# A change to a kernel

A Trainium2 kernel in Tile. Each change is traced through the code before it is run; then its result is given, and at the end why.

## The inputs

From the reference program:

~~~python
D_MODEL = 1024
BATCH = 1
SEQ = 1024
DEPTH = 2
N_MIXERS = 4
N_PER_MIXER = tuple((DEPTH - m + N_MIXERS - 1) // N_MIXERS for m in range(N_MIXERS))
PLE_DIM = 256
ROPE_THETA = 10000.0
EPS = 1e-6
Q_BLOCK = 128
D_FF = (-((-8 * D_MODEL) // 3) + 255) // 256 * 256
GLA_HEADS = 4
GLA_DK = D_MODEL // 2
GLA_DV = D_MODEL
GLA_HK = GLA_DK // GLA_HEADS
GLA_HV = GLA_DV // GLA_HEADS
GLA_RANK = 16
GLA_TAU = 16.0
GLA_CHUNK = 64
GLA_IN = 2 * GLA_DK + 2 * GLA_DV + 2 * GLA_RANK
DIFF_HEAD_DIM = 64
DIFF_HEADS = D_MODEL // (2 * DIFF_HEAD_DIM)
DIFF_IN = 3 * D_MODEL
SSD_D_INNER = 2 * D_MODEL
SSD_HEAD_DIM = 64
SSD_HEADS = SSD_D_INNER // SSD_HEAD_DIM
SSD_GROUPS = 8
SSD_STATE = 128
SSD_CONV = 5
SSD_CHUNK = 128
SSD_CONV_DIM = SSD_D_INNER + 2 * SSD_GROUPS * SSD_STATE
SSD_IN = SSD_D_INNER + SSD_CONV_DIM + 2 * SSD_HEADS
DIL_PAIRS = ((128, 1), (512, 4), (2048, 16))
DIL_GROUPS = len(DIL_PAIRS)
DIL_HEADS = 16
DIL_HEAD_DIM = 64
DIL_IN = 3 * DIL_GROUPS * DIL_WIDTH
~~~

The reference program's inputs, by name, type and shape:

~~~text
x: float32 [1, 1024, 1024]
p: float32 [2, 1, 1024, 256]
norm_mix: float32 [2, 1024]
norm_ffn: float32 [2, 1024]
ffn_w_in: float32 [2, 1024, 5632]
ffn_w_out: float32 [2, 2816, 1024]
ple_norm: float32 [2, 1024]
ple_w_gate: float32 [2, 1024, 1024]
ple_w_proj: float32 [2, 256, 1024]
gla_w_in: float32 [1, 1024, 3104]
gla_w_gate_f: float32 [1, 16, 512]
gla_b_gate_f: float32 [1, 512]
gla_w_gate_b: float32 [1, 16, 512]
gla_b_gate_b: float32 [1, 512]
gla_g_out: float32 [1, 256]
gla_w_out: float32 [1, 1024, 1024]
diff_w_in: float32 [1, 1024, 3072]
diff_g_q: float32 [1, 2, 64]
diff_g_k: float32 [1, 2, 64]
diff_lam_q1: float32 [1, 64]
diff_lam_k1: float32 [1, 64]
diff_lam_q2: float32 [1, 64]
diff_lam_k2: float32 [1, 64]
diff_g_sub: float32 [1, 128]
diff_w_out: float32 [1, 1024, 1024]
ssd_w_in: float32 [0, 1024, 6208]
ssd_conv_w: float32 [0, 5, 4096]
ssd_conv_b: float32 [0, 4096]
ssd_dt_bias_f: float32 [0, 32]
ssd_a_log_f: float32 [0, 32]
ssd_dt_bias_b: float32 [0, 32]
ssd_a_log_b: float32 [0, 32]
ssd_d: float32 [0, 32]
ssd_g_norm: float32 [0, 2048]
ssd_w_out: float32 [0, 2048, 1024]
dil_w_in: float32 [0, 1024, 9216]
dil_g_q: float32 [0, 3, 64]
dil_g_k: float32 [0, 3, 64]
dil_w_out: float32 [0, 1024, 1024]
~~~

## The kernel

This version passes the check below. Parts that the changes do not touch are left out, as marked.

~~~python
import itertools
import math
from contextlib import ExitStack
import concourse.bass as bass
import concourse.tile as tile
from concourse import mybir
from concourse._compat import with_exitstack
F32 = mybir.dt.float32
F32R = mybir.dt.float32r
U32 = mybir.dt.uint32
AF = mybir.ActivationFunctionType
ALU = mybir.AluOpType
AX = mybir.AxisListType
PSUM = bass.MemoryType.PSUM
DRAM = bass.MemoryType.DRAM
P = 128
S = 1024
D = 1024
KT = D // P
NT = S // P
DFF = 2816
NJ = DFF // P
NG = NJ // 2
EPS = 1e-6
GH = 4
GDV = 256
CH = 64
NC = S // CH
TAU = 16.0
Q_SCALE = 128 ** -0.5
PACE, PACE_END = 0.67, 0.72
DH = 8
LAMBDA_INIT = 0.8 - 0.6 * math.exp(-0.3)
# ... lines 34 to 40 stand in the diff
"""
def f32(ap):
    return ap.bitcast(F32)
def sl(i, n=P):
    return slice(i * n, (i + 1) * n)
def both(pair, *idx):
    return pair[0][idx], pair[1][idx]
@with_exitstack
def kernel_body(
    ctx: ExitStack,
    tc: tile.TileContext,
    x, p, norm_mix, norm_ffn, ffn_w_in, ffn_w_out, ple_norm, ple_w_gate, ple_w_proj,
    gla_w_in, gla_w_gate_f, gla_b_gate_f, gla_w_gate_b, gla_b_gate_b, gla_g_out, gla_w_out,
    diff_w_in, diff_g_q, diff_g_k, diff_lam_q1, diff_lam_k1, diff_lam_q2, diff_lam_k2,
    diff_g_sub, diff_w_out,
    c_ident, c_mask, c_rope,
    out,
    dbg=None,
):
    nc = tc.nc
    x = x[0]
    out = out[0]
    const = ctx.enter_context(tc.tile_pool(name="const", bufs=1))
    praw = ctx.enter_context(tc.tile_pool(name="praw", bufs=4))
    pw = ctx.enter_context(tc.tile_pool(name="pw", bufs=6))
    ph = ctx.enter_context(tc.tile_pool(name="ph", bufs=8))
    tiny = ctx.enter_context(tc.tile_pool(name="tiny", bufs=4))
    psA = ctx.enter_context(tc.tile_pool(name="psA", bufs=2, space=PSUM))
    psB = ctx.enter_context(tc.tile_pool(name="psB", bufs=4, space=PSUM))
    dram = ctx.enter_context(tc.tile_pool(name="dram", bufs=1, space=DRAM))
    mhalf = const.tile([P, 8], F32, name="mhalf")
    bg = const.tile([P, 2, GH], F32, name="bg")
    rs = const.tile([P, GH, NT], F32, name="rs")
    ls = const.tile([P, 2], F32, name="ls")
    neglam = const.tile([P, 1], F32, name="neglam")
    const.tile([P, 24], F32, name="pad0")
    tiny.tile([P, 8], F32, tag="pad", name="pad1")
    ident = const.tile([P, P], F32, name="ident")
    nc.sync.dma_start(ident, c_ident)
    identr = const.tile([P, P], F32R, name="identr")
    nc.vector.tensor_copy(identr, ident)
    nc.vector.memset(mhalf, -0.5)
    def ptA(name):
        return psA.tile([P, 2, 512], F32, tag="A", name=name)
    def ptB(name):
        return psB.tile([P, 512], F32, tag="B", name=name)
    def ht(name, shape=None):
        return ph.tile([P] + (shape or [D]), F32, tag="h", name=name)
    def rawt(name, shape=None):
        return praw.tile([P] + (shape or [D]), F32, tag="raw", name=name)
    def open_pool(name, side="left"):
        return tc.alloc_tile_pool(name=name, bufs=1, side=side, reuse_waits="tile")
    def hi_lo(src, hi, lo, lo_eng=None):
        nc.scalar.copy(hi, src)
        (lo_eng or nc.vector).tensor_tensor(lo, src, f32(hi), ALU.subtract)
    def load_w(src, shape, name, pair=None, lo_eng=None):
        raw = rawt(name + "_raw", shape)
        nc.sync.dma_start(raw, src)
        pair = pair or tuple(pw.tile([P] + shape, F32R, tag="w", name=f"{name}{i}") for i in range(2))
        hi_lo(raw, pair[0], pair[1], lo_eng or nc.gpsimd)
        return pair
    def w_cols(w, k0, nk, c0, ncol):
        return w[k0 * P:(k0 + nk) * P, c0:c0 + ncol].rearrange("(k p) f -> p k f", p=P)
    def load_cols(w, k0, nk, c0, ncol, name):
        return load_w(w_cols(w, k0, nk, c0, ncol), [nk, ncol], name)
    def block_t(pool, name, bufs=2):
        return pool.tile([P, 4, D], F32R, tag="x", name=name, bufs=bufs)
    def load_wout(w, pools, bufs, name, engs, lead=1):
        wo, raw = [], {}
        for k in range(-1, KT):
            for i in range(0 if k < 0 else k + lead, min(k + lead + 1, KT)):
                raw[i] = rawt(f"{name}{i}_raw")
                nc.sync.dma_start(raw[i], w[sl(i), :])
            if k >= 0:
                if k % 4 == 0:
                    blk = [block_t(pools[k // 4], f"{name}{k}{z}", bufs) for z in range(2)]
                wo.append(both(blk, ALL, k % 4))
                hi_lo(raw.pop(k), *wo[k], engs[k % len(engs)])
            yield wo
    def mm3(ps, lhs, rhs, start, stop, **kw):
# ... lines 121 to 124 left out
    def rstd_of(ss, n, scale, name):
        r = tiny.tile([P, n], F32, tag=f"rstd{n}", name=name)
        nc.gpsimd.tensor_scalar(r, ss, scale, EPS, ALU.mult, ALU.add)
# ... lines 128 to 170 left out
    def gla(hx, hx_pool, gain):
# ... lines 172 to 201 left out
        class W:
            def __init__(self, c0, ncol, name, pool=pw, tag="w", src=w_in, kt=KT):
                self.c0, self.ncol, self.name, self.pool, self.tag, self.src, self.kt = c0, ncol, name, pool, tag, src, kt
                self.nk = min(KT, 1024 // ncol)
                self.raw, self.pair = {}, {}
            def load(self, parts=None):
                for i in parts or self.parts():
                    self.raw[i] = rawt(f"{self.name}_raw{i}", [self.nk, self.ncol])
                    nc.sync.dma_start(self.raw[i], w_cols(self.src, i * self.nk, self.nk, self.c0, self.ncol))
            def split(self, i, eng=nc.gpsimd):
                raw = self.raw.pop(i)
                pools = [(self.pool, self.tag), (self.pool, self.tag) if self.kt == KT else (ph, "h")]
                pair = tuple(z.tile([P, self.nk, self.ncol], F32R, tag=tag, name=f"{self.name}_{i}{j}")
# ... lines 215 to 217 left out
                for c in range(2):
                    eng.tensor_tensor(*(z[:, sl(c, self.nk * self.ncol // 2)] for z in flat), ALU.subtract)
# ... lines 220 to 224 left out
        def trans_proj(w, dst, key, nm):
            t = ht(nm + "T", [2, 512])
# ... lines 227 to 281 left out
        def v_out(h):
            def emit(t, ps):
                v = pool.tile([P, 2, GDV], F32, tag="v", name=f"v{h}_{t}", bufs=7)
# ... lines 285 to 287 left out
        def r_out(h):
            def emit(t, ps):
                r = pool.tile([P, 2, GDV], F32, tag="r", name=f"r{h}_{t}", bufs=2)
# ... lines 291 to 293 left out
        def jobs(names):
            offs = {"q": (0, P), "k": (512, P), "v": (1024, GDV), "r": (2048, GDV)}
            ws = [W(offs[n][0] + h * offs[n][1], offs[n][1], f"w{n}{h}") if n != "p" else
                  W(0, D, "wp0", src=ple_w_proj[0], kt=2) for n, h in names]
# ... lines 298 to 302 left out
            for j, (n, h) in enumerate(names):
# ... lines 304 to 307 left out
                elif n == "p":
# ... lines 309 to 333 left out
            st["end"] = True
        st = {}
# ... lines 336 to 338 left out
        def ga(h, d, half):
            st["gt", h, d, half] = tmp = rawt(f"gt{h}{d}{half}", [2, 512])
            nc.scalar.activation(tmp[:, 0, :], st["gp", h, d, half], AF.Abs, bias=bg[:, d, h:h + 1])
        def gn(h, d, half):
            nc.vector.tensor_scalar(st["gt", h, d, half][:, 1, :], st.pop(("gp", h, d, half)), bg[:, d, h:h + 1], 0.0,
                                    ALU.add, ALU.min)
        def gx(h, d, half):
            tmp = st["gt", h, d, half]
            nc.scalar.activation(tmp[:, 0, :], tmp[:, 0, :], AF.Exp, scale=-1.0)
        def gl(h, d):
            for half in range(2):
                tmp = st["gt", h, d, half]
                nc.scalar.activation(tmp[:, 0, :], tmp[:, 0, :], AF.Ln, bias=1.0)
        def gs(h, d, half, eng=nc.gpsimd):
            tmp = st["gt", h, d, half]
            eng.tensor_tensor(tmp[:, 1, :], tmp[:, 1, :], tmp[:, 0, :], ALU.subtract)
        def gc(h, d, half):
            if (h, d) not in gate:
                gate[h, d] = (ht(f"B{h}_{d}"), pool.tile([P, 4, NT], F32, tag="mid", name=f"mid{h}_{d}", bufs=4))
            Bh, la = gate[h, d][0][:, sl(half, 512)], st.pop(("gt", h, d, half))[:, 1, :]
            f = slice(None, None, 1 - 2 * d)
            nc.vector.tensor_tensor_scan(Bh[:, f], gcon["reset"], la[:, f], 0.0, ALU.mult, ALU.add)
        def gd(h, d):
# ... lines 362 to 364 left out
            mid, end = one(CH - 1 + d), one(P - 1 if d == 0 else 0)
            nc.gpsimd.tensor_scalar(m[:, 0, :], mid, 1.0 / TAU, None, ALU.mult)
            nc.gpsimd.tensor_scalar(m[:, 1, :], mid, -1.0 / TAU, None, ALU.mult)
            nc.gpsimd.tensor_tensor(m[:, 2, :], end, mid, ALU.subtract)
            a, nxt = (slice(0, NT - 1), slice(1, NT))[::1 - 2 * d]
            nc.gpsimd.tensor_tensor(m[:, 2, a], m[:, 2, a], mid[:, nxt], ALU.add)
# ... lines 371 to 441 left out
        def w(x):
# ... lines 443 to 448 left out
            else:
                y = prev(x)
                nc.vector.scalar_tensor_tensor(w_, st["w", y], alpha(y), ps, ALU.mult, ALU.add)
# ... lines 452 to 471 left out
        def oad(x):
            h, d, t = x
            if d == 0:
# ... lines 475 to 478 left out
                else:
                    nc.vector.tensor_tensor(o, ob[:, t, :], ps, ALU.add)
# ... lines 481 to 484 left out
        def og(x):
            h, d, t = x
            if d == 0:
# ... lines 488 to 491 left out
                if t == NT - 1 or h == GH - 1:
                    nc.gpsimd.tensor_scalar(rs[:, h, c], rs[:, h, c], 1.0 / GDV, EPS, ALU.mult, ALU.add)
                    nc.gpsimd.tensor_tensor(rs[:, h, c], rs[:, h, c], mhalf[:, c], op=ALU.pow)
        core = {"e0": lambda x: e(x, 0), "e1": lambda x: e(x, 1), "q": q, "k": k, "hi": hi, "lo": lo, "kup": kup, "kuh": kuh,
                "kul": kul, "vvh": vvh, "vvl": vvl, "sp": sp, "sev": sev, "cp": cp, "ph": ph_, "pl": pl, "up": up, "w": w,
# ... lines 497 to 502 left out
        def split_z():
            wz["pair"] = pair = tuple(pw.tile([P, KT, P], F32R, tag="w", name=f"wz{i}") for i in range(2))
# ... lines 505 to 511 left out
        wv = W(1024, GDV, "wv0", ph, "h")
# ... lines 513 to 515 left out
        def LX(t):
            xs[t] = ht(f"x{t}")
            nc.sync.dma_start(xs[t], x[sl(t), :])
        def GL():
# ... lines 520 to 544 left out
        def QK(n, half):
# ... lines 546 to 549 left out
            if half == 0:
                t = ht(n + "0T", [2, 512])
# ... lines 552 to 568 left out
        order = [
# ... lines 570 to 573 left out
            ("gc00", -12), ("sh", -2), ("oad", -2), ("gc01", -14), ("F", 0), ("gm00", -7), ("ph", -1),
# ... lines 575 to 579 left out
        go, hs, done, wo = {}, [], [], []
        def gate_l(t):
            new = ht if t < 2 else rawt
# ... lines 583 to 592 left out
        tiles = out_tiles(hs, x, wo, gate_l, gate_c, "go")
        calls, tick, LO, LEAD = 0, 0, len(steps), 7
        def core_step(s):
            nonlocal calls, tick
            for name, off in order:
# ... lines 598 to 608 left out
                elif name == "W":
# ... lines 610 to 612 left out
                elif name[0] == "g":
# ... lines 614 to 616 left out
                elif 0 <= i < len(steps):
                    core[name](steps[i])
        start_ops = {
            "LX": LX, "GL": GL, "SQ": SQ, "MU": MU, "TR": TR, "VM": VM, "ZM": ZM,
            "wvL": lambda i: wv.load((i,)), "wqL": wq.load, "wkL": wk.load, "zL": load_z, "wgL": load_gates, "CL": load_consts,
            "wvS": lambda i: wv.split(i), "wvV": lambda i: wv.split(i, nc.vector), "wqS": lambda: wq.split(0),
            "wkS": lambda: wk.split(0), "wqV": lambda: wq.split(0, nc.vector), "wkV": lambda: wk.split(0, nc.vector),
            "zS": split_z, "wgS": split_gates,
# ... lines 625 to 635 left out
                core_step(s)
        pool.release()
        return hs, itertools.chain(done, tiles)
    mid = {}
    def out_tiles(hs, h_dram, wo, load, comp, nm):
        src, pair = {}, {}
        for i in range(NT + 2):
            if i == 0:
                load(0)
            if i + 1 < NT:
                load(i + 1)
            if i < NT:
                hs.append(ht(f"{nm}h{i}"))
                nc.sync.dma_start(hs[i], h_dram[sl(i), :])
            if 1 <= i <= NT:
                pair[i - 1] = tuple(pw.tile([P, KT, P], F32R, tag="w", name=f"{nm}t{i}{j}") for j in range(2))
                transpose_t(src.pop(i - 1), pair[i - 1][0], pair[i - 1][1], f"{nm}t{i - 1}")
            if i < NT:
                src[i] = comp(i)
            if i >= 2:
                t = i - 2
                if (t, -1) in mid:
                    mid[t, -1]()
                for n in range(2):
                    ps = ptA(f"{nm}{t}{n}")[:, 0, :]
                    for k in range(KT):
                        mm3(ps, both(pair[t], ALL, k), both(wo[k], ALL, sl(n, 512)), k == 0, k == KT - 1)
                        if k % 2:
                            yield None
                    nc.vector.tensor_tensor(hs[t][:, sl(n, 512)], hs[t][:, sl(n, 512)], ps, ALU.add)
                    if (t, n) in mid:
                        mid[t, n]()
            yield i - 2
    def ffn(layer, hs, tiles, g, hx_pools, bufs, next_pool, early):
        w_in, w_out = ffn_w_in[layer], ffn_w_out[layer]
        h_mid = dram.tile([S, D], F32, name=f"h_mid{layer}")
        a_dram = dram.tile([8, NG, P, 2, 512], F32, name=f"a_dram{layer}")
        E = mybir.EngineType
        pool = open_pool(f"fx{layer}")
        T = {p: block_t(pool, f"f{layer}T{p}", 4) for p in (1, 2, 7, 6)}
        lo_half, hi_half = sl(0, 512), sl(1, 512)
        st = {}
        def nsq(t):
            nc.sync.dma_start(h_mid[sl(t), :], hs[t])
            if dbg is not None:
                nc.sync.dma_start(dbg[3 * layer, sl(t), :], hs[t])
            junk = pw.tile([P, D], F32, tag="w", name=f"nf{layer}{t}sq")
            ss = tiny.tile([P, 1], F32, tag="ss", name=f"nf{layer}{t}ss")
            nc.scalar.activation(junk, hs[t], AF.Square, accum_out=ss)
            st["r", t] = rstd_of(ss, 1, 1.0 / D, f"nf{layer}{t}r")
            st["xn", t] = junk if t == NT - 1 else hs[t]
        def nmul(t):
            nc.vector.scalar_tensor_tensor(st["xn", t], hs[t], st.pop(("r", t)), g, ALU.mult, ALU.mult)
            hs[t] = st.pop(("xn", t))
        def turn(src, t, i):
            ps = ptB(f"nf{layer}{t}t{i}").rearrange("p (k t) -> p k t", t=P)
            for k in range(4):
                nc.tensor.transpose(ps[:, k, :], src[:, sl(k)], ident)
            return ps
        def put(p, src, t, lo_eng=None):
            c = t // 2
            hi_lo(src.rearrange("p (k t) -> p k t", t=P) if len(src.shape) == 2 else src,
                  T[p][:, :, sl(c)], T[p][:, :, sl(4 + c)], lo_eng)
        def flat(ps):
            return ps.rearrange("p k t -> p (k t)")
        def put_x(t):
            if t % 2 == 0:
                for i, p in enumerate((1, 2)):
                    ps = turn(hs[t][:, sl(i, 512)], t, i)
                    put(p, ps, t)
                    nc.scalar.copy(hs[t][:, sl(i, 512)], flat(ps))
                return
            e, o = hs[t - 1], hs[t]
            a, b = (turn(o[:, sl(i, 512)], t, i) for i in range(2))
            t2 = pw.tile([P, 512], F32, tag="w", name=f"nf{layer}{t}t2")
            nc.scalar.copy(o[:, hi_half], flat(b))
            nc.vector.tensor_tensor(e[:, lo_half], flat(a), e[:, lo_half], ALU.subtract)
            nc.vector.tensor_tensor(o[:, lo_half], o[:, hi_half], flat(a), ALU.subtract)
            nc.vector.tensor_tensor(t2, o[:, hi_half], e[:, lo_half], ALU.subtract)
            nc.gpsimd.tensor_tensor(e[:, hi_half], e[:, hi_half], t2, ALU.subtract)
# ... lines 716 to 724 stand in the diff
            nc.sync.dma_start(r, w_cols(w_in, 4 * i, 4, c0, 256))
        def a_of(u, p):
            r0, r1 = st["raw", u, 0], st["raw", u, 1]
            if p in (5, 6):
# ... lines 729 to 744 stand in the diff
            a12 = a_of(u, 2)
            nc.gpsimd.tensor_tensor(a12, a12, a_of(u, 6), ALU.subtract)
        def split_a(u, p):
            src = a_of(u, p)
            st["a", u, p] = w = pw.tile([P, 2, 4, P], F32R, tag="w", name=f"f{layer}_{u}w{p}")
            hi_lo(src, w[:, 0], w[:, 1])
        def prod(u, p):
            bank = {2: "Z", 5: "Y", 3: "Y"}.get(p, "X")
            if p in (1, 2, 5):
                nm = f"f{layer}_{u}ps{p}"
                st[bank, u] = ptA(nm)[:, 0, :] if p == 1 else ptB(nm)
            ps = st[bank, u]
            w = st.pop(("a", u, p))
            for k in range(4):
                mm3(ps, (w[:, 0, k], w[:, 1, k]), (T[p][:, k, lo_half], T[p][:, k, hi_half]), k == 0 and p in (1, 2, 5), k == 3,
                    skip_group_check=True)
        def evac(u, p):
            u1, u2, u5 = (st["cr"].rearrange("p a (b c) -> p (a b) c", c=512)[:, 3 * (u % 2) + i, :] for i in range(3))
            X, Y, Z = (st.get((b, u)) for b in "XYZ")
            jp = u // 2
            if p in (1, 6, 5):
                nc.scalar.copy(*{1: (u1, X), 6: (u2, X), 5: (u5, Y)}[p])
                if p != 5 or u > 1:
                    return
            if u < 2 and p in (7, 5):
                if p == 7:
                    return
            i, z, part, ps = {2: (0, 0, u1, Z), 7: (1, 1, u5, X), 5: (1, 1, u5, X), 3: (0, 1, u2, Y), 4: (1, 0, None, X)}[p]
            if u % 2 == 0:
                if ("sil", jp, i) not in st:
                    st["sil", jp, i] = ht(f"f{layer}_{jp}sil{i}", [2, 512])
                sil = st["sil", jp, i][:, z, :]
                if part is not None:
                    nc.vector.tensor_tensor(sil, part, ps, ALU.add)
                nc.scalar.activation(sil, ps if part is None else sil, AF.Silu)
            else:
                sil = st["sil", jp, i][:, z, :]
                if part is not None:
                    nc.vector.tensor_tensor(part, part, ps, ALU.add)
                nc.vector.tensor_tensor(sil, sil, ps if part is None else part, ALU.mult)
                if p == 4:
                    later_o.extend(sums_o(jp))
        later_o = []
        def sums_o(jp):
            (x21, x11), (x22, x12) = ((z[:, 0, :], z[:, 1, :]) for z in (st.pop(("sil", jp, i)) for i in range(2)))
            tmp = {}
            def sums(i):
                if i == 0:
                    s12 = ht(f"f{layer}_{jp}o", [2, 512])
                    tmp["s1"], tmp["s2"] = s12[:, 0, :], s12[:, 1, :]
                    nc.vector.tensor_tensor(tmp["s1"], x21, x22, ALU.add)
                elif i == 1:
                    nc.vector.tensor_tensor(x21, x11, x21, ALU.subtract)
                elif i == 2:
                    nc.vector.tensor_tensor(tmp["s2"], tmp["s1"], x11, ALU.subtract)
                else:
                    nc.vector.tensor_tensor(x12, x12, tmp["s2"], ALU.subtract)
            def split(p):
                src = {1: x11, 7: x21, 2: x12, 4: x22, 3: x12}.get(p)
                pair = ht(f"f{layer}_{jp}o{p}", [2, 512]).bitcast(F32R)
                hi_lo(tmp["s1" if p == 5 else "s2"] if src is None else src, pair[:, 0, :], pair[:, 1, :])
                nc.sync.dma_start(a_dram[p, jp], f32(pair))
            return [lambda f=f, i=i: f(i) for f, i in ((sums, 0), (sums, 1), (split, 1), (sums, 2), (split, 7), (split, 2), (split, 4),
                                                       (sums, 3), (split, 5), (split, 6), (split, 3))]
        Y = lambda *pt: [("y",) + z for z in pt]
        seq = [(0, 1), "M", (0, 2), "X", (1, 1), *Y((5, 0)), (1, 2), *Y((5, 2), (3, 0), (4, 0)), (0, 6),
               *Y((5, 4), (3, 2)), (1, 6), *Y((5, 6), (3, 4), (4, 2)), (0, 7), *Y((3, 6), (4, 4)), (1, 7), *Y((4, 6)),
               (0, 5), (1, 5), (0, 3), (1, 3), (0, 4), (1, 4)]
        for u in range(2, NJ):
            seq += [(u, p) for p in (1, 2, 6, 5, 7, 3, 4)]
        prods = [z for z in seq if len(z) == 2]
        def prepare(n):
            u, p = prods[n]
            if p == 1 and u < NJ - 1:
                for i in range(2):
                    load_a(u + 1, i)
            if ("tmp", u) not in st and p in (5, 6, 7):
                sums_a(u)
            split_a(u, p)
            if p == 2:
                st["a12", u] = True
# ... lines 826 to 832 stand in the diff
        def open_out():
            for i in range(4):
                st["blk", i] = pool.tile([P, 4, D], F32, tag="x", name=f"f{layer}blk{i}", bufs=4)
        def b_row(i, j):
            return st["blk", i][:, j, :] if j < 4 else st["blk", 2][:, 2 * i + j - 4, :]
        def load_b(g, i, j):
            nc.sync.dma_start(b_row(i, j), w_out[sl(2 * (chunks[g][0] + j) + i), :])
        def b_of(p, j):
            if p in (1, 7, 2, 3):
                return b_row(p in (2, 3), j)[:, hi_half if p in (7, 3) else lo_half]
            return st["blk", 3].rearrange("p a (b c) -> p (a b) c", c=512)[:, j, :]
        def load_a_pair(n):
            g, p, j = osteps[n]
            st["oa", n] = a = praw.tile([P, 2, 512], F32R, tag="raw", name=f"f{layer}o{n}a")
            nc.sync.dma_start(f32(a), a_dram[p, chunks[g][0] + j])
        def split_o(n):
            g, p, j = osteps[n]
# ... lines 850 to 860 stand in the diff
                sub(b(7), b(3), b(7))
        def out_step(n):
            g, p, j = osteps[n]
            last = j == chunks[g][1] - 1
            if j == 0 and p == 1:
                st["X"] = [z[:, i, :] for z in [ptA(f"f{layer}o{g}x{i}") for i in range(2)] for i in range(2)]
                st["Y"] = [ptB(f"f{layer}o{g}y{i}") for i in range(4)]
            if j == 0 and p == 2 and g == len(chunks) - 1:
                st["Y"] = [z[:, i, :] for z in [ptA(f"f{layer}o{g}z{i}") for i in range(2)] for i in range(2)]
            acc = st["X" if p in (1, 6, 7, 4) else "Y"]
            a, b = st.pop(("oa", n)), st.pop(("ob", n))
            for r in range(4):
                mm3(acc[r], (a[:, 0, sl(r)], a[:, 1, sl(r)]), (b[:, 0, :], b[:, 1, :]), j == 0 and p in (1, 5, 2), last,
                    skip_group_check=True)
                if last and r % 2:
                    for i in (r - 1, r):
                        add_o(g, p, i, acc[i])
        def add_o(g, p, r, ps):
            h = {1: (1, 0), 2: (1, 0), 5: (0, 1), 7: (0, 1), 6: (1, 1), 3: (1, 1), 4: (0, 0)}[p]
            t, half = 2 * r + h[0], h[1]
            if t not in out_h:
                out_h[t] = ht(f"f{layer}h{t}")
            h = out_h[t][:, sl(half, 512)]
            if g == 0 and p in (1, 5, 6, 4):
                nc.scalar.copy(h, ps)
            else:
                nc.vector.tensor_tensor(h, h, ps, ALU.add)
        def residual():
            for t in TILES:
                z = pw.tile([P, D], F32, tag="w", name=f"f{layer}hm{t}")
                nc.sync.dma_start(z, h_mid[sl(t), :])
                yield
                nc.vector.tensor_tensor(out_h[t], out_h[t], z, ALU.add)
        with tc.manual_schedule(engines={E.PE, E.DVE, E.Activation, E.Pool}):
            at = {"mul": 0, "put": 0}
            def advance(t, n):
                if n < 0:
                    while at["mul"] < t:
                        nmul(at["mul"])
                        at["mul"] += 1
                else:
                    behind = t - at["put"]
                    for _ in range(behind if n == 1 or t == NT - 1 else behind > 1):
                        if at["put"] < at["mul"]:
# ... lines 905 to 910 stand in the diff
                for n in (-1, 0, 1):
                    mid[t, n] = lambda t=t, n=n: advance(t, n)
            for t in tiles:
                if t is None or t < 0:
                    continue
                if t == NT - 2:
                    for i in range(2):
                        load_a(0, i)
                nsq(t)
            T.update((p, block_t(hx_pools[i % len(hx_pools)], f"f{layer}T{p}", bufs)) for i, p in enumerate((5, 3, 4)))
            st["cr"] = block_t(hx_pools[-1], f"f{layer}cr", bufs).bitcast(F32)
            n = 0
            ready = 3
            for z in seq:
                if z == "M":
                    nmul(NT - 1)
                elif z == "X":
                    put_x(NT - 1)
                elif len(z) == 3:
                    put_y(*z[1:])
                else:
                    while ready < min(n + (4 if n < 6 else 5), len(prods)):
                        prepare(ready)
                        ready += 1
                    if n == len(prods) - 6:
# ... lines 936 to 944 stand in the diff
                        split_o(0)
                    if n == len(prods) - 2:
                        split_o(1)
# ... lines 948 to 962 stand in the diff
                    split_o(n + 2)
                    g2, p2, j2 = osteps[n + 2]
                    if p2 in (7, 2) and g2 + 1 < len(chunks) and j2 < chunks[g2 + 1][1]:
                        bload.append((g2 + 1, int(p2 == 2), j2))
                if bload:
                    load_b(*bload.pop(0))
                if n >= 14 and n % 4 == 0:
                    next(later, None)
                if n == 50:
                    res = residual()
                if n >= 50 and n % 2 == 0:
                    next(res, None)
                out_step(n)
                if g == len(chunks) - 1 and (p, j) == (4, chunks[g][1] - 1):
                    early(0, out_h)
                if g == len(chunks) - 1 and (p, j) == (2, 1):
                    early(1, out_h)
            for _ in later:
                pass
            pool.release()
        return [out_h[t] for t in range(NT)]
    TILES = (0, 2, 4, 6, 1, 3, 5, 7)
    PLACE = {t: i for i, t in enumerate(TILES)}
    def ple_weights(layer, pools, bufs):
        blk = [block_t(pools[i % len(pools)], f"pg{layer}{i}", bufs) for i in range(4)]
        wgt = []
        def load():
            raw = {}
            for i in range(KT + 1):
                if i < KT:
                    raw[i] = pw.tile([P, D], F32, tag="w", name=f"pw{layer}{i}_raw")
                    nc.sync.dma_start(raw[i], ple_w_gate[layer][sl(i), :])
                k = i - 1
                if k >= 0:
                    wgt.append(both(blk[2 * (k // 4):2 * (k // 4) + 2], ALL, k % 4))
                    hi_lo(raw.pop(k), *wgt[k])
                yield
        return wgt, load()
    class Ple:
        def __init__(self, layer, g, wgt):
            self.layer, self.g, self.wgt, self.st = layer, g, wgt, {}
        def sq(self, t):
            nm = f"pn{self.layer}{t}"
            xn = pw.tile([P, D], F32, tag="w", name=nm + "xn")
            ss = tiny.tile([P, 1], F32, tag="ss", name=nm + "ss")
            nc.scalar.activation(xn, self.hs[t], AF.Square, accum_out=ss)
            self.st["xn", t] = xn, rstd_of(ss, 1, 1.0 / D, nm + "r")
        def mul(self, t):
            norm_mul(*self.st["xn", t], self.hs[t], self.g)
        def tr(self, t):
            nm = f"pn{self.layer}{t}"
            self.st["pair", t] = pair = tuple(pw.tile([P, KT, P], F32R, tag="w", name=f"{nm}{i}") for i in range(2))
            transpose_t(self.st.pop(("xn", t))[0], *pair, nm)
        def load(self, t):
            if t < NT:
                self.st["pp", t] = pp = self.scr.tile([P, D], F32, tag="pp", name=f"pl{self.layer}{t}pp", bufs=2)
                nc.sync.dma_start(pp, pp_dram[self.layer][sl(t), :])
        def gate(self, t, n, w=512):
            pair = self.st["pair", t]
            self.st["g", t, n] = ps = ptA(f"pl{self.layer}{t}g{n}")[:, 0, 0:w]
            for k in range(KT):
                mm3(ps, both(pair, ALL, k), both(self.wgt[k], ALL, sl(n, w)), k == 0, k == KT - 1)
        def add(self, t, n, w=512):
            sig = self.scr.tile([P, 512], F32, tag="sig", name=f"pl{self.layer}{t}s{n}", bufs=2)[:, 0:w]
            nc.scalar.activation(sig, self.st.pop(("g", t, n)), AF.Sigmoid)
            pp, h = (z[:, sl(n, w)] for z in (self.st["pp", t], self.hs[t]))
            nc.vector.tensor_tensor(sig, sig, pp, ALU.mult)
            nc.vector.tensor_tensor(h, h, sig, ALU.add)
        def nsq(self, t):
            nm = f"nd{t}"
            last = PLACE[t] == NT - 1
            junk = (pw if last else praw).tile([P, D], F32, tag="w" if last else "raw", name=nm + "sq")
            ss = tiny.tile([P, 1], F32, tag="ss", name=nm + "ss")
            nc.scalar.activation(junk, self.hs[t], AF.Square, accum_out=ss)
            self.st["nx", t] = self.hs[t] if 4 <= PLACE[t] < NT - 1 else junk, rstd_of(ss, 1, 1.0 / D, nm + "r")
        def nmul(self, t):
            norm_mul(*self.st["nx", t], self.hs[t], self.g2)
        def ntr(self, t, hx):
            transpose_t(self.st.pop(("nx", t))[0], *hx_t(hx, PLACE[t]), f"nd{t}")
    class Values:
        def __init__(self):
            self.raws, self.wv = {}, {}
            self.dram = dram.tile([S, D], F32, name="v_dram")
        def load(self, b, i):
            if b < 4:
                self.raws[b, i] = r = rawt(f"dwv{b}{i}_raw", [4, 256])
                nc.sync.dma_start(r, w_cols(diff_w_in[0], 4 * i, 4, 2 * D + b * 256, 256))
        def split(self, b, i):
            if b < 4:
                self.wv[b, i] = tuple(ht(f"dwv{b}{i}{j}", [4, 256]) for j in range(2))
                hi_lo(self.raws.pop((b, i)), *(w.bitcast(F32R) for w in self.wv[b, i]))
        def blocks(self, hx, between):
            for b in range(4):
                for half in range(2):
# ... lines 1057 to 1071 left out
                    v = pw.tile([P, 4, 256], F32, tag="w", name=f"dvo{b}{half}")
# ... lines 1073 to 1075 left out
    def diff(hx, hx_pools, h_dram, val, between):
# ... lines 1077 to 1087 left out
        def constants():
# ... lines 1089 to 1091 left out
            nc.vector.tensor_reduce(ls, lam[:, 4:6, :], AX.X, ALU.add)
            nc.scalar.activation(ls, ls, AF.Exp)
            nc.vector.tensor_tensor(neglam, ls[:, 1:2], ls[:, 0:1], ALU.subtract)
            nc.vector.tensor_scalar(neglam, neglam, -LAMBDA_INIT, None, ALU.add)
        N = DH * NT
        DRAIN = 0
        wq, wv, kst, qs, vs, st = {}, {}, {}, {}, {}, {}
# ... lines 1099 to 1105 left out
        def split_v(h):
            if h < DH:
                vs[h] = tuple(pw.tile([P, NT, P], F32R, tag="w", name=f"dv{h}{j}") for j in range(2))
# ... lines 1109 to 1117 left out
        def split_hi(hh, i):
            if hh < DH:
                src, tag = (ph, "h") if hh % 2 else (pw, "w")
                pair = tuple(src.tile([P, 4, 256], F32R, tag=tag, name=f"dw{hh}{i}{j}") for j in range(2))
                wq[hh, i] = pair
                nc.scalar.copy(pair[0], raws[hh, i])
        def split_lo(hh, i, eng, part=None):
            if hh < DH:
                pair, raw = wq[hh, i], raws[hh, i]
                c = ALL if part is None else sl(part, 2)
                eng.tensor_tensor(pair[1][:, c], raw[:, c], f32(pair[0][:, c]), ALU.subtract)
# ... lines 1129 to 1141 left out
        def ex(i, c):
            m, l = st["mx", i]
            st["e", i, c] = e = ht(f"da{i}e{c}", [2, 512])
# ... lines 1145 to 1152 left out
        def d(i):
            e = st["e", i, 0]
            (nc.gpsimd if i >= N - DRAIN else nc.vector).scalar_tensor_tensor(e, st.pop(("e", i, 1)), st.pop(("cf", i)), e, ALU.mult, ALU.add)
# ... lines 1156 to 1211 left out
        def sq(u):
            ps = st.pop(("dp", u))[:, 0:256]
            tmp = rawt(f"dp{u}tmp", [4, 256])
            st["p", u] = tmp
            nc.scalar.copy(tmp[:, 1, :], ps)
            nc.scalar.activation(tmp[:, 0, :], ps, AF.Square)
        def red(u):
            st["ss4", u] = ss = tiny.tile([P, 4], F32, tag="ss4", name=f"dp{u}ss")
            nc.vector.tensor_reduce(ss, g4(st["p", u][:, 0, :]), AX.X, ALU.add)
# ... lines 1221 to 1228 left out
        def ab(u):
            tmp, rope = st["p", u], st.pop(("rope", u))
            qk, a, b = tmp[:, 1, :], tmp[:, 2, :], tmp[:, 3, :]
# ... lines 1232 to 1235 left out
        def add(u):
            tmp = st["p", u]
            nc.gpsimd.tensor_tensor(tmp[:, 2, :], tmp[:, 2, :], tmp[:, 3, :], ALU.add)
# ... lines 1239 to 1270 left out
        stages = {"S0": lambda i: qkt(i, 0), "S1": lambda i: qkt(i, 1), "max0": lambda i: mx(i, 0), "max1": lambda i: mx(i, 1),
# ... lines 1272 to 1275 left out
                  "mm": pmm, "sq": sq, "red": red, "rstd": rstd, "n": n, "g": g, "ab": ab, "add": add,
# ... lines 1277 to 1282 left out
        order = [
# ... lines 1284 to 1287 left out
            ("V", 0), ("tqc", 7), ("hi0", -2), ("max0", 0), ("oc", -2), ("add", 9), ("wA1", 6), ("d", -1), ("W", 0),
            ("P", 0), ("S1", 0), ("hlh", 9), ("max1", 0), ("V", 0), ("exp0", 0), ("V", 0), ("g", 10), ("T1", -2),
            ("hll", 9), ("hi1", -2), ("mm", 11), ("wE1", 6), ("ab", 10), ("P", 0), ("sq", 11), ("exp1", 0), ("wL1", 7),
            ("add", 10), ("wQ0", 7), ("lo0", -2), ("wD1", 6), ("T0", -1), ("S0", 1), ("ob", -2), ("vD", -1), ("T1", -1),
# ... lines 1292 to 1311 left out
        def period(m):
            for name, off in order:
# ... lines 1314 to 1325 left out
                if name[0] in "wv":
                    i, end = (m + off) / 4, DH
# ... lines 1328 to 1330 left out
                elif name in ("AV", "oc", "ob", "ocp", "sq2", "orr", "out"):
                    i, end = m + off, N // 2
                else:
                    i, end = 2 * m + off, N
                if 0 <= i < end:
                    stages[name](i)
        do = {}
        def ple_proj():
# ... lines 1339 to 1347 left out
            def split(i):
                pair = pw.tile([P, 2, 2, 256], F32R, tag="w", name=f"pp1h{i}")
# ... lines 1350 to 1376 left out
        with tc.manual_schedule(engines={E.PE, E.DVE, E.Activation, E.Pool}):
            gen = val.blocks(hx, between)
            for _ in range(6):
                piece()
            for m in range(-6, N // 2 + 4):
# ... lines 1382 to 1387 left out
                if m == N // 2 - 5:
                    hs, done = [], []
                    wgen = load_wout(w_out, hx_pools, 2, "dwo", (nc.gpsimd,))
                    wo = next(wgen)
                    tiles = out_tiles(hs, h_dram, wo, load_o, do.pop, "do")
                if m == N // 2 + 1:
                    for _ in pgen:
                        pass
                for _ in range((m >= N // 2) + (m == N // 2)):
                    done.append(next(t for t in tiles if t is not None))
        pool.release()
        return hs, itertools.chain(done, tiles)
    hx_pool = open_pool("hxg", "right")
    hx = [half_tiles(hx_pool, i, "hxg", 4) for i in range(2)]
    hs, tiles = gla(hx, hx_pool, norm_mix[0])
    h_dram = dram.tile([S, D], F32, name="h_dram")
    for layer in range(2):
# ... lines 1405 to 1411 left out
        def early(i, out_h):
            it = ple["it"]
            it.hs = out_h
# ... lines 1415 to 1420 left out
        hs = ffn(layer, hs, tiles, g, pools, 4 // len(pools), ple_pool, early)
        dump(3 * layer + 1, hs)
# ... lines 1423 to 1426 left out
        it.hs = hs
        it.scr = scr = open_pool(f"ple{layer}")
        dst = h_dram if layer == 0 else out
        if layer == 0:
            val = Values()
            it.g2 = scr.tile([P, D], F32, name="g2")
            nc.sync.dma_start(it.g2, norm_mix[1].partition_broadcast(P))
        E = mybir.EngineType
        with tc.manual_schedule(engines={E.PE, E.DVE, E.Activation, E.Pool}):
            it.load(TILES[0])
            it.load(TILES[1])
            def store(t, c0, c1):
                for d in (dst,) if dbg is None else (dst, dbg[3 * layer + 2]):
                    nc.sync.dma_start(d[sl(t), c0:c1], hs[t][:, c0:c1])
            for i, t in enumerate(TILES):
# ... lines 1442 to 1451 left out
                it.add(t, 0)
# ... lines 1453 to 1458 left out
                for n, w in ((2, 256), (3, 256)) if last else ((1, 512),):
                    it.gate(t, n, w)
                    it.add(t, n, w)
# ... lines 1462 to 1475 left out
        if layer == 0:
            hxd_pools = (hx0_pool, hx1_pool)
            hs, tiles = diff(hx_d, hxd_pools, h_dram, val, lambda i: it.ntr(TILES[4 + i], hx_d))
# ... lines 1479 to 1501 left out
def kernel(**inputs):
# ... lines 1503 to 1512 left out
    for name, a in given.items():
        arrays[f"in_{name}_dram"] = a
        args.append(nc.dram_tensor(f"in_{name}_dram", a.shape, _mybir.dt.from_np(a.dtype), kind="ExternalInput").ap())
    for i, (shape, dtype) in enumerate(_OUTS):
        dt = _mybir.dt.from_np(_np.dtype(dtype))
        args.append(nc.dram_tensor(f"out_{i}_dram", shape, dt, kind="ExternalOutput").ap())
# ... lines 1519 to 1522 left out
~~~

## The check

Each version is built for the chip and then run in the instruction-level simulator with its race detector on. The run must end, and the outputs must be finite and agree with the reference within bounds. A version can fail by a data race, a semaphore race, a deadlock, NaN or inf, wrong values, a read of memory that it has not written, or a refusal by the build. The simulator fills memory that was never written with NaN and refuses most reads of bytes that still belong to an earlier tile. Tile gives a tile its slot at its first write; tiles of one tag take their slots in the order in which the code first writes them, while other ready work may be reordered; a deadlock over slots is found when the kernel is built.

## Change 1, to the kernel above

~~~diff
--- before.py
+++ after.py
@@ -34,7 +34,7 @@
 ATT_SCALE = 64 ** -0.5
 ALL = slice(None)
 START = """
-GL LX6 LX7 SQ6 wvL0 wvL1 SQ7 MU6 LX5 LX3 MU7 wvV0 LX4 zL wgL wvS1 TR6 TR7 SQ5 SQ4 wqL VM7 MU5 LX2 SQ3 zS MU4 TR5 LX1 wgS
+LX6 GL LX7 SQ6 wvL0 wvL1 SQ7 MU6 LX5 LX3 MU7 wvV0 LX4 zL wgL wvS1 TR6 TR7 SQ5 SQ4 wqL VM7 MU5 LX2 SQ3 zS MU4 TR5 LX1 wgS
 MU3 VM6 TR4 VM5 wqV SQ2 wkL MU2 LX0 SQ1 TR3 SQ0 MU1 VM4 MU0 TR2 ZM1 TR1 wkS TR0 CL VM3 gm11 gm01 ZM0 ga11 gn11 Q1 ga01
 gm10 gx01 ga10 gm00 gx11 gn10 gx10 gn01 ga00 gn00 C-6 gx00 gl1 gl0 gs01 F gs10 gc10 K1 gs11 gc01 gs00 gc11 gc00 gd1 VM1
 C-5 Q0 gd0 K0 C-4 C-3 C-2 VM0 gal0 VM2 gal1 C-1
@@ -716,9 +716,7 @@
             put(6, t2, t)
             put(7, o[:, lo_half], t)
         def put_y(p, t):
-            src, eng = {5: (hs[t][:, lo_half], nc.vector), 4: (hs[t][:, hi_half], nc.vector),
-                        3: (hs[t + 1][:, hi_half], nc.vector if t == NT - 2 else nc.gpsimd)}[p]
-            put(p, src, t, eng)
+            put(p, {5: hs[t][:, lo_half], 4: hs[t][:, hi_half], 3: hs[t + 1][:, hi_half]}[p], t)
         def load_a(u, i):
             c0 = (u % 2) * DFF + (u // 2) * 256
             st["raw", u, i] = r = rawt(f"f{layer}_{u}a{i}", [4, 256])
@@ -729,16 +727,14 @@
                 return st["tmp", u][p - 5].rearrange("p (k c) -> p k c", c=P)
             return {1: r0[:, :, 0:P], 7: r0[:, :, P:256], 2: r1[:, :, 0:P], 3: r1[:, :, 0:P], 4: r1[:, :, P:256]}[p]
         def sums_a(u):
-            if u == 0:
-                st["tmp", u] = [st["cr"][:, 3, z] for z in (lo_half, hi_half)]
-            elif u == 1:
+            if u == 1:
                 st["tmp", u] = [st["cr"][:, 2, hi_half], st["cr"][:, 1, lo_half]]
             else:
-                tmp = ht(f"f{layer}_{u}s", [2, 512])
+                tmp = (pw if u == 0 else ph).tile([P, 2, 512], F32, tag="w" if u == 0 else "h", name=f"f{layer}_{u}s")
                 st["tmp", u] = [tmp[:, i, :] for i in range(2)]
             s1, s2 = a_of(u, 5), a_of(u, 6)
             a11, a21, a22 = a_of(u, 1), a_of(u, 7), a_of(u, 4)
-            nc.gpsimd.tensor_tensor(s1, a21, a22, ALU.add)
+            (nc.vector if u == 1 else nc.gpsimd).tensor_tensor(s1, a21, a22, ALU.add)
             nc.gpsimd.tensor_tensor(s2, s1, a11, ALU.subtract)
             nc.gpsimd.tensor_tensor(a21, a11, a21, ALU.subtract)
         def sums_a2(u):
@@ -826,7 +822,7 @@
             if ("a12", u) in st and ("tmp", u) in st:
                 del st["a12", u]
                 sums_a2(u)
-        chunks = ((0, 6), (6, 5))
+        chunks = ((0, 5), (5, 6))
         osteps = [(g, p, j) for g, (_, c) in enumerate(chunks)
                   for p in ((1, 5, 6, 3, 7, 4, 2) if g == len(chunks) - 1 else (1, 5, 6, 3, 7, 2, 4)) for j in range(c)]
         out_h = {}
@@ -850,11 +846,11 @@
             b = lambda q: b_of(q, j)
             sub = lambda dst, x, y: nc.vector.tensor_tensor(dst, x, y, ALU.subtract)
             st["ob", n] = z = pw.tile([P, 2, 512], F32R, tag="w", name=f"f{layer}o{n}b")
+            if p == 6:
+                sub(b(6), b(3), b(5))
             hi_lo(b(p), z[:, 0, :], z[:, 1, :])
             if p == 1:
                 sub(b(5), b(7), b(1))
-            elif p == 5:
-                sub(b(6), b(3), b(5))
             elif p == 6:
                 sub(b(4), b(2), b(6))
             elif p == 3:
@@ -905,6 +901,7 @@
                             put_x(at["put"])
                             at["put"] += 1
                     if (t, n) == (NT - 1, 0):
+                        sums_a(0)
                         for i in range(3):
                             prepare(i)
             for t in range(1, NT):
@@ -936,9 +933,9 @@
                         open_out()
                         bload = [(0, i, j) for i in range(2) for j in range(chunks[0][1])]
                     if n >= len(prods) - 6:
-                        for z0 in bload[:2 if n < len(prods) - 1 else 1]:
+                        for z0 in bload[:1 if n < len(prods) - 2 else 2]:
                             load_b(*z0)
-                        del bload[:2 if n < len(prods) - 1 else 1]
+                        del bload[:1 if n < len(prods) - 2 else 2]
                     if len(prods) - 5 <= n < len(prods) - 2:
                         load_a_pair(n - len(prods) + 5)
                     if n == len(prods) - 3:
@@ -948,15 +945,15 @@
                     prod(*z)
                     u, p = z
                     evac(u, p)
-                    if later_o:
-                        later_o.pop(0)()
+                    for _ in range(1 + (u == NJ - 2)):
+                        if later_o:
+                            later_o.pop(0)()
                     n += 1
             mid.clear()
             later = next_pool()
             for n, (g, p, j) in enumerate(osteps):
-                for _ in range(2):
-                    if later_o:
-                        later_o.pop(0)()
+                if later_o:
+                    later_o.pop(0)()
                 if n + 3 < len(osteps):
                     load_a_pair(n + 3)
                 if n + 2 < len(osteps):
~~~

### Trace

1. Hunks in order.
- START: `LX6` moves before `GL`; tag "h" and a DMA.
- `put_y`: all three products use the default low engine (vector).
- `sums_a`: u == 0 scratch moves from `st["cr"][:, 3]` to a pw tile, tag "w"; for u == 1 the first add goes to vector.
- `chunks` becomes `((0, 5), (5, 6))`; this touches `osteps`, `b_row`, `a_dram` and `w_out` indices.
- `split_o`: `sub(b(6), b(3), b(5))` moves from the p == 5 step to before the split at p == 6.
- `advance`: `sums_a(0)` runs before `prepare(0..2)`.
- `bload` slices: 1 per product, then 2 for the last two.
- `later_o`: two pops per product for u == 20, and one pop per out step instead of two.

2. START. Does `GL` need to precede the first `LX`? `LX` only makes `ht("x6")` and loads it. The body of `GL` is left out. `SQ6` still follows both, and no printed line shows a conflict.

3. `put_y`. `hi_lo` writes `hi` on scalar and then `lo` with `(lo_eng or nc.vector)`. The operands are SBUF tiles, legal on vector, and the result does not depend on the engine.

4. `sums_a(0)` early. Are the raws present? `load_a(0, i)` is issued when tile 6 is yielded, and `mid[7, 0]` fires in the following trip, so both raws have a writer. Does the early sum spoil a later split? It rewrites only a21, which is p = 7 in its summed form; a11 stays intact for `split_a(0, 1)`. At `prepare(1)`, `split_a(0, 2)` reads a12, the flag is then set, and `sums_a2(0)` changes a12 after that read. (0,3) needs the changed form. At (0,6), `("tmp", u) not in st` is false, so nothing is summed twice. Values hold.

5. Slots of tag "w", 6 of them. At `mid[7, 0]`: pair[7] holds 2, tmp 1, splits 0, 1 and 2 hold 3, total 6. `nsq(7)` takes its junk after pair[7] is finished by matmuls coded earlier. At n = 0, `prepare(3)` gives splits 0..3, tmp and junk: 6. At n = 1, split 0 is freed by `prod(0,1)`, giving 1..4 plus two, again 6. "X" takes t2 in the slot of split 1, leaving 2, 3, 4, t2, junk and tmp. At n = 2, `prepare(5)` waits only for t2, whose readers are coded earlier. At n = 5, splits 5..8 plus junk and tmp make 6, and split 8 is (0,5), the last reader of tmp. At n = 6, splits 6..10 plus junk make 6. It is tight with no cycle.

6. `sums_a(1)`: s1 sits in half 5 of `cr` and s2 in half 2. `evac(0, 5)` writes half 2 at n = 8, after split (1,6), index 5. `evac(1, 5)` writes half 5 at n = 9, with split index 9 prepared before it. The vector add reads two SBUF inputs starting at partition 0, so the Trainium skill's quadrant warning does not apply. The gpsimd reader of s1 gets its ordering from Tile.

7. `later_o`. For jp = 9 the list is extended at (19,4): one pop there, then 7 products of u = 20 with two pops each, so it empties. For jp = 10 it is extended at (21,4), where op 0 is popped, and out steps n = 0..9 pop ops 1..10. Could `out_h` starve it in tag "h" (8 slots)? p = 1 ends at n = 4 and takes 4 tiles; the one sil tile still in use and s12 make 6, leaving two for the pair tiles. p = 5 ends at n = 9 and takes 4 more, making 8. The pop of op 10, `(split, 3)`, stands before `out_step(9)`, so its pair and x12 can be released. No cycle. `a_dram[:, 10]` is read only in group 1, long after.

8. Initial `bload` is now 2 * 5 = 10 rows. Products len-6..len-3 load one each: (0,0,0)..(0,0,3). The last two load two each: (0,0,4), (0,1,0), (0,1,1), (0,1,2). Out steps 0 and 1 pop (0,1,3) and (0,1,4). Is row i = 1, j = 4 in time? With the moved subtraction, `b(3)` is first read at p == 6, osteps 10..14, split from n = 8 on. It is in time. For p = 1, j = 4, split at n = 2, row (0,0,4) is loaded.

9. The moved subtraction. `b_of(5, j)`, `b_of(6, j)` and `b_of(4, j)` are one place, `blk[3]` half j. At p = 5 it holds b5, which is split then; at p = 6 it becomes b3 - b5 in place and is then split, and then `sub(b(4), b(2), b(6))` runs. b3 is not altered between. The values are the same.

10. Group 1 now has 6 rows. Which lines load them? Only this append:
`if p2 in (7, 2) and g2 + 1 < len(chunks) and j2 < chunks[g2 + 1][1]:`
`bload.append((g2 + 1, int(p2 == 2), j2))`.
Here j2 is the index inside group 0, from `for j in range(c)` with c = 5, so j2 runs 0..4. The bound `j2 < 6` never bites. First trip: p2 = 7, j2 = 0 appends (1,0,0). Middle: j2 = 2 appends (1,0,2). Last: j2 = 4 appends (1,0,4). p2 = 2 likewise gives (1,1,0)..(1,1,4). With g2 = 1, `g2 + 1 < len(chunks)` is false. Hence (1,0,5) and (1,1,5) are never appended. The initial list holds only group 0, and `load_b` is called from no other printed place; this whole loop is printed.

11. Who else writes those bytes? `b_row(0, 5)` is `st["blk", 2][:, 1, :]` and `b_row(1, 5)` is `st["blk", 2][:, 3, :]`. Rows j = 4 of both groups write rows 0 and 2 of that block. Group 0 has no j = 5, so its loads do not write rows 1 and 3, and the in-place subs of `split_o` touch only j <= 4. So rows 1 and 3 of blk 2 receive nothing since `open_out` took the block.

12. The reader. osteps has 35 entries for group 0; group 1, p = 1 is n = 35..40, so n = 40 is (1, 1, 5). `split_o(40)`, called at n = 38, does `hi_lo(b(1), ...)`: scalar copies `blk[2][:, 1, lo_half]`. Tag "x" has bufs=4 in this pool, and its slots held T[1], T[2], T[7] and T[6]. The bytes read are those of an earlier T tile, never written as part of blk2. The previous split `((0, 6), (6, 5))` loaded five rows out of six trips, so this appears only with the swap.

13. Weighing. The START move, `put_y`, the pw scratch, the pops and the moved subtraction all close. The missing loads of w_out rows for j = 5 of group 1 occur on every schedule, already in layer 0. A build-time cycle is not seen: tags "w" and "h" fit exactly. The forecast is a refused read of unwritten or stale bytes of blk 2 at `split_o(40)`; wrong values or NaN would be only its consequence.

Verdict before the run: it reads memory that it has not written, or goes out of bounds (chance of passing: 3 in 100).

### Result

The version read memory that it had not written, or went out of bounds.

~~~text
RuntimeError: Attempt to read data for sbuf tensor f0blk2_9722 (id: 1352) accessed memory that's potentially conflicting with
  - f0T6_5951 (line 107, id: 977)
~~~

## Trying a fix

Steps 10 to 12 found it: `f0blk2_9722` (id 1352) is `blk[2]`, and `f0T6_5951` (line 107, id 977) is the earlier tile whose bytes remain. The repair must queue both j = 5 rows of group 1; the append sets their order.

~~~diff
--- before.py
+++ after.py
@@ -960,6 +960,8 @@
                     split_o(n + 2)
                     g2, p2, j2 = osteps[n + 2]
-                    if p2 in (7, 2) and g2 + 1 < len(chunks) and j2 < chunks[g2 + 1][1]:
-                        bload.append((g2 + 1, int(p2 == 2), j2))
+                    if p2 in (7, 2) and g2 + 1 < len(chunks):
+                        nrow = chunks[g2 + 1][1]
+                        end = nrow if j2 == chunks[g2][1] - 1 else min(j2 + 1, nrow)
+                        bload += [(g2 + 1, int(p2 == 2), jn) for jn in range(j2, end)]
                 if bload:
                     load_b(*bload.pop(0))
~~~

At n = 22 rows (1,0,4) and (1,0,5) are queued, and at n = 27 rows (1,1,4) and (1,1,5). One pop per step loads the last at n = 29, before `split_o(35)` at n = 33. Rows 1 and 3 of `blk[2]` have no use in group 0, so nothing is overwritten. The main risk left is a race elsewhere that the first fault hid; no tile is added. Chance of passing: 88 in 100.

The patched version passed the check.

The pass confirms that the two missing rows were the fault; the patched version was not run on a chip. The patch cures it: both rows are loaded before their first reader, with no wait added for order's sake. It gives up no part of the change, and the printed code shows no second place to mend. The START move, `put_y` and the pops ran only together, so none is proven alone.

## Why change 1 failed

The deciding rule comes from the stated check: most reads of bytes that still belong to an earlier tile are refused. Taking a slot does not fill it, so each row that `b_row` hands to a split needs its own `load_b` first. Before the change, group 0 had 6 trips and group 1 only 5 rows, so the bound on `j2` merely trimmed. By the code, a chip would multiply stale activations as weights; not run.

The trace in hindsight. Steps 10 to 12 decided it. Recounted, the 35 entries of group 0 put (1, 1, 5) at n = 40, as the trace says. Step 2 rested on the left-out body of `GL`, and step 6 left ordering to Tile. Step 11 is wrong to say that `open_out` took the block: Tile gives `blk[2]` its slot at its first write, which is the load of row (0,0,4). Rows 1 and 3 stay without a writer all the same. The failing run names no instruction, so that the copy in `split_o(40)` was the first such read is likely, not shown. The patched version keeps the START move, `put_y`, the pw scratch, the pops and the moved subtraction, and passes in the simulator, which supports those closures there only.

To carry over. When the sizes of two groups change, count the loads queued for the second group while the first group's index runs, and compare them with the rows the second group reads. A bound that only trims cannot supply a row beyond the first group's count.
